# A change to a kernel

A Trainium2 kernel in Tile. Each change is traced through the code before it is run; then its result is given, and at the end why.

## The inputs

From the reference program:

~~~python
D_MODEL = 1024
BATCH = 1
SEQ = 256
DEPTH = 1
D_MIX = D_MODEL
N_GROUPS = 4
GROUP_W = D_MIX // N_GROUPS
A_HEADS = 4
A_QK_DIM = GROUP_W // A_HEADS // 2
A_V_DIM = 2 * A_QK_DIM
B_HEADS = 4
B_HEAD_DIM = GROUP_W // B_HEADS
MOBA_BLOCK = 256
MOBA_TOPK = 3
C_HEADS = 4
C_V_DIM = GROUP_W // C_HEADS
C_K_DIM = C_V_DIM // 2
GLA_RANK = 16
GLA_TAU = 16.0
GLA_CHUNK = 64
D_WIDTH = GROUP_W
D_BLOCKS = 4
D_BLOCK_DIM = D_WIDTH // D_BLOCKS
CONV_W = 4
LRU_C = 8.0
N_EXPERTS = 32
TOP_K = 4
D_FF = D_MODEL
SWIGLU_ALPHA = 1.702
SWIGLU_LIMIT = 7.0
MOE_BLOCK = 128
Q_BLOCK = 128
EPS = 1e-6
A_Q = A_HEADS * 2 * A_QK_DIM
A_K = A_HEADS * 2 * A_QK_DIM
A_V = A_HEADS * A_V_DIM
B_Q = GROUP_W
B_K = GROUP_W
B_V = GROUP_W
C_Q = C_HEADS * C_K_DIM
C_K = C_HEADS * C_K_DIM
C_V = C_HEADS * C_V_DIM
C_G = GLA_RANK
C_R = C_HEADS * C_V_DIM
D_X = D_WIDTH
D_G = D_WIDTH
D_IN = A_Q + A_K + A_V + B_Q + B_K + B_V + C_Q + C_K + C_V + C_G + C_R + D_X + D_G
DEPTH_2 = 2
SSD_EXPAND = 2
def setup_inputs(seed=0):
    out = dict(first_inputs(seed))
    for name, value in second_inputs(seed + 1).items():
        if name != "x":
            out[name + "_2"] = value
    return out
def setup_inputs(seed=0):
    import zlib
    import numpy as np
    out = dict(_drawn_inputs(seed))
    spreads = {}
    factors = {'a_q_gain': 4.051,
     'a_k_gain': 4.673,
     'a_lam_k1': 3.68,
     'a_lam_q2': 200.0,
     'a_out_gain': 3.04,
     'b_q_gain': 8.0,
     'b_k_gain': 8.0,
     'c_b_g': 3.78,
     'c_out_gain': 4.027,
     'd_conv_b': 2.675,
     'd_b_a': 30.257,
     'd_b_x': 8.0,
     'router_b': 2.974,
     'exp_b_up': 8.0,
     'exp_b_down': 8.0,
     'ffn1_post_g_2': 3.593,
     'mix_post_g_2': 2.726,
     'ssd_d_2': 4.616,
     'ssd_norm_g_2': 3.051,
     's5_lambda_re_2': 64.0,
     's5_lambda_im_2': 24.496,
     's5_b_re_2': 34.368,
     's5_b_im_2': 35.064,
     's5_c_re_2': 34.488,
     's5_c_im_2': 34.488,
     's5_log_step_2': 25.68,
     'ffn2_pre_g_2': 4.119,
     'ffn2_post_g_2': 16.505}
    for name, (base, spread) in spreads.items():
        noise = np.random.default_rng([zlib.crc32(name.encode()), seed]).standard_normal(out[name].shape)
        drawn = base * np.exp(spread * noise) if base else spread * noise
        out[name] = __import__('jax').numpy.asarray(drawn.astype(out[name].dtype))
    for name, factor in factors.items():
        out[name] = (out[name] * factor).astype(out[name].dtype)
    return out
~~~

## The kernel

This version passes the check below. Parts that the changes do not touch are left out, as marked.

~~~python
import math
from contextlib import ExitStack, contextmanager
import numpy as np
import concourse.bacc as bacc
import concourse.bass as bass
import concourse.tile as tile
from concourse import mybir
from concourse.bass_utils import run_bass_kernel_spmd
F32 = mybir.dt.float32
F32R = mybir.dt.float32r
I32 = mybir.dt.int32
AF = mybir.ActivationFunctionType
ALU = mybir.AluOpType
P = 128
T = 256
KD = 8
EPS = 1e-6
def dram_ap(t, offset, dims):
    return bass.AP(tensor=t.tensor, offset=t.offset + offset, ap=[list(d) for d in dims])
# ... lines 20 to 23 left out
        self.tiles = tiles
# ... lines 25 to 33 left out
        self.count, self.table = 0, None
# ... lines 35 to 56 left out
    def written(self, a, by=None):
# ... lines 58 to 64 left out
    def mark(self, a, end, by=None):
# ... lines 66 to 95 left out
class Engine:
    def __init__(self, engine, cost, clocks):
        self.engine, self.cost, self.clocks, self.clock = engine, cost, clocks, 0.0
    def __getattr__(self, name):
        f, c = getattr(self.engine, name), self.clocks
        def call(out, *args, **kw):
# ... lines 102 to 116 left out
            c.count += 1
# ... lines 118 to 123 left out
class Thread:
    def __init__(self, gen, ready, lab, small):
        self.gen, self.wait, self.done, self.ready, self.lab, self.small = gen, 0, False, ready, lab, small
    def step(self):
        if self.done:
            return
        try:
            r = next(self.gen)
            self.wait = r or 0
        except StopIteration:
            self.done = True
class Core:
    EARLY, SOON, MORE, POOL, ACT, PLAIN, LEAN = 0.7, 0.0, 2.0, 2.0, 1.0, -2.0, 0.5
# ... lines 137 to 147 stand in the diff
        self.nc, self.tc, self.a, self.o, self.voff = nc, tc, ins, outs, off
        pool = lambda name, **k: ctx.enter_context(tc.tile_pool(name=name, bufs=1, **k))
        self.sb, self.ps_pool = pool("sb"), pool("ps", space=bass.MemoryType.PSUM)
# ... lines 151 to 153 left out
        self.srcs, self.keys, self.order = [], [], []
        self.raws, self.halves, self.uses, self.rings = {}, {}, {}, {}
        self.room = dict(raw=self.NRAW, ps=8)
        self.du = self.sh = self.sl = self.uh = 0
# ... lines 158 to 163 left out
    def phase(self, raws, halves, n4, n2, n1, end):
        self.end, self.last = end, sum(u < end for u in self.order)
        self.NRAWX = self.room["rawx"] = raws
        self.room.update(p4=n4, p2=n2, ps=8)
        self.NHALF, self.NP4, self.NP2, self.NP1 = halves, n4, n2, n1
        with self.tc.tile_pool(name=f"pages{n4}", bufs=1) as self.pages:
            yield
        self.pages = None
    def t(self, shape, tag, bufs=1, dt=F32):
        self.n += 1
        pool = self.sb if tag in self.KEEP or self.pages is None else self.mid if tag in self.MID else self.pages
        tile = pool.tile(list(shape), dt, name=f"{self.lab}_{tag}_{self.n}", tag=tag, bufs=bufs)
        self.nc.reuse(tile, self.rings.setdefault((id(pool), tag), []), bufs)
        return tile
    def p4(self, shape, dt=F32):
        return self.t(shape, "p4", self.NP4, dt)
    def p2(self, shape, dt=F32):
        return self.t(shape, "p2", self.NP2, dt)
    def p1(self, shape=(P, T), dt=F32):
        return self.t(shape, "p1", self.NP1, dt)
    def fm(self, n=2, dt=F32):
        return FM([self.p4([P, 4, T], dt) for _ in range(n)])
    def psum(self):
        self.n += 1
        tile = self.ps_pool.tile([P, 512], F32, name=f"{self.lab}_ps_{self.n}", tag="ps", bufs=8)
        self.nc.reuse(tile, self.rings.setdefault("ps", []), 8)
        return tile
    def scratch(self, shape, tag):
        self.n += 1
        return self.dr.tile(list(shape), F32, name=f"{tag}_{self.n}", tag=f"{tag}_{self.n}")
    def vec(self, name):
        off, n = self.voff[name]
        return self.vecs[:, off:off + n]
    def consts(self):
        nc = self.nc
        q = nc.gpsimd
        self.ident = self.t([P, P], "ident")
        q.memset(self.ident, 1.0)
        q.affine_select(self.ident, self.ident, pattern=[[1, P]], base=0, channel_multiplier=-1, compare_op=ALU.is_equal, fill=0.0)
        self.causal = self.t([P, P], "causal")
        q.memset(self.causal, 1.0)
        q.affine_select(self.causal, self.causal, pattern=[[1, P]], base=0, channel_multiplier=-1, compare_op=ALU.is_ge, fill=0.0)
        for name, val, shape in (("ones_d", 1.0 / 1024.0, [P, P]), ("ones_g", 1.0 / 512.0, [P, P]), ("eps", EPS, [P, 1]), ("one", 1.0, [P, 1]),
                                 ("one32", 1.0, [32, P])):
            t = self.t(shape, name)
# ... lines 209 to 216 stand in the diff
        for key, src, *use in items:
            self.keys.append(key)
            self.srcs.append(src)
            if use:
                self.uses[len(self.keys) - 1] = use[0]
# ... lines 222 to 228 stand in the diff
            tag = "rawx" if own else "raw"
            self.room[tag] -= 1
            raw = self.t([P, 2048], tag, self.NRAWX if own else self.NRAW)
            self.nc.sync.dma_start(raw, self.srcs[self.du])
            self.raws[self.du] = raw, tag
            self.du += 1
    def load_to(self, unit):
        self.load()
        while self.du <= unit:
# ... lines 238 to 247 left out
    def use_up(self, unit):
        while self.uses and min(self.uses) <= unit:
# ... lines 250 to 254 left out
    def half_tag(self):
        own = self.sh < 2 * self.last and self.sh % self.NHALF >= 4
        return ("x", self.NHALF - 4, self.pages) if own else ("", 4, self.sb)
# ... lines 258 to 285 left out
    def split_high(self):
        u, i = self.order[self.sh // 2], self.sh % 2
        self.load_to(u)
        x, n, _ = self.half_tag()
# ... lines 290 to 305 left out
    def half(self, key, held=1):
# ... lines 307 to 312 left out
    def spawn(self, gen, wait=0, small=False):
        c = self.nc
        th = Thread(gen, c.end if self.stepping else c.tensor.clock, self.lab, small)
        th.wait = wait
        self.threads.insert(sum(t.small for t in self.threads) if small else len(self.threads), th)
        return th
# ... lines 319 to 331 left out
        lab, now, self.later = self.lab, self.later, []
# ... lines 333 to 339 left out
        self.lab = lab
# ... lines 341 to 345 left out
        c, lab = self.nc, self.lab
        n, c.end, self.stepping, self.lab = c.count, 0.0, True, th.lab
        th.step()
        th.lab, self.lab, self.stepping = self.lab, lab, False
# ... lines 350 to 354 left out
    def tick(self, budget):
        if self.static:
            self.due()
            for th in list(self.threads):
                th.wait -= th.wait > 0
                while not th.done and not th.wait:
# ... lines 361 to 391 left out
    def finish(self, *ths):
        self.rounds(lambda: all(th.done for th in ths), ths)
# ... lines 394 to 398 left out
    def need(self, **n):
        lab = self.lab
        while not self.has(n):
            yield 1
        self.take(n)
        self.lab = lab
# ... lines 405 to 408 left out
    def give(self, **n):
        for k, m in n.items():
            self.room[k] += m
# ... lines 412 to 418 left out
        self.nc.scalar.activation(r, ps, AF.Abs_reciprocal_sqrt, bias=self.eps)
# ... lines 420 to 423 left out
        v.scalar_tensor_tensor(t, ps, EPS, r, op0=ALU.add, op1=ALU.mult)
# ... lines 425 to 428 left out
    def either(self, n, *ins):
        ready = max([self.nc.written(a) for a in ins], default=0.0)
        return self.v if max(self.v.clock, ready) + n * 0.00104 <= max(self.q.clock, ready) + n * 0.00215 else self.q
# ... lines 432 to 444 left out
        self.grab(p2=1)
# ... lines 446 to 450 left out
        self.grab(ps=1)
        return self.psum()
    def mean(self, sqs, ones):
        ps = self.psum()[:, :T]
# ... lines 455 to 457 left out
    def unit_mm(self, key, x, ps, ms=(0, 1)):
# ... lines 459 to 465 left out
class Block2(Core):
# ... lines 467 to 482 left out
    def mixer_units(self, l):
        wi = self.a["win2"]
# ... lines 485 to 498 left out
        ps = self.psum()
        for _ in range(2 * n):
# ... lines 501 to 504 left out
        self.lab = "bnd"
# ... lines 506 to 528 left out
        self.grab(p4=4)
# ... lines 530 to 557 left out
        self.grab(ps=1)
# ... lines 559 to 570 left out
        self.lab = "close"
        banks, sqs = fin
        sqs.append(self.square1(banks[3][:, T:]))
        self.grab(ps=1, p2=4)
# ... lines 575 to 587 left out
    def ffn(self, l, x, banks, gpost, gpre):
        nc, v = self.nc, self.v
        lead, xu, rstd = self.boundary(x, banks, gpost, gpre, "gu")
        self.lab = "ffn"
# ... lines 592 to 627 left out
        acc += [self.bank() for _ in range(4)]
        for i in range(1, 11):
            for j in (2 * i, 2 * i + 1):
                ps = up(j)
                ths.append(self.defer(lambda j=j, ps=ps: act(j, ps)))
            down(i - 1)
        self.give(p4=4)
        self.finish(*ths)
        self.warm_rsqrt(acts[21][0].bitcast(F32))
        ws = [self.half(("dn", 10), i + 1) for i in range(2)]
# ... lines 638 to 644 left out
    def cmul(self, orr, oi, ar, ai, br, bi, t1, t2, v=None):
        v = v or self.either(t1.free_size() * 6)
        v.tensor_mul(t1, ar, br)
        v.tensor_mul(t2, ai, bi)
        yield
        v.tensor_sub(orr, t1, t2)
        v.tensor_mul(t1, ar, bi)
        yield
# ... lines 653 to 665 stand in the diff
        q.dma_start(lr, a["s5_lr"][l])
# ... lines 667 to 687 stand in the diff
        v.tensor_scalar(kk, ph, 1.0 / (2 * math.pi), 12582912.0, op0=ALU.mult, op1=ALU.add)
        v.tensor_scalar_add(kk, kk, -12582912.0)
        c1 = 6.28125
# ... lines 691 to 695 left out
        v.tensor_scalar(ph, ph, pi, -pi, op0=ALU.min, op1=ALU.max)
        th, ex, em, rho = (sm() for _ in range(4))
        yield 1
# ... lines 699 to 704 stand in the diff
        self.lab = "s5b"
        v.tensor_mul(s2, s2, s2)
        v.tensor_scalar(cs, s2, -2.0, 1.0, op0=ALU.mult, op1=ALU.add)
# ... lines 708 to 715 left out
        v.tensor_scalar_add(rho, em, 1.0)
        x1, x2 = kk, n2
        pr, pim = [sm() for _ in range(4)], [sm() for _ in range(4)]
# ... lines 719 to 725 stand in the diff
        v.tensor_mul(den, lr, lr)
        v.tensor_mul(x1, li, li)
        v.tensor_add(den, den, x1)
# ... lines 729 to 845 stand in the diff
            for g in range(2):
                rows = slice(g * 64, g * 64 + 64)
                for ri in range(2):
                    nc.sync.dma_start(LT[ri][rows], dram_ap(ld, ((ri * 2 + g) * 4 * NP + hf * H) * 64, [[NP * 64, 4], [0, 16], [1, H * 64]]))
                    nc.sync.dma_start(BT[ri][rows], dram_ap(a["s5_bt"], (((l * 2 + ri) * 2 + g) * 16 * NP + hf * H) * 64,
                                                            [[0, 4], [NP * 64, 16], [1, H * 64]]))
                for j in range(4):
                    r0 = g * 64 + j * 16
                    nc.sync.dma_start(tp[r0:r0 + 16], dram_ap(kd, hf * H * 32 * 112 + g * 16 * 112 + (3 - j) * 16,
                                                              [[112, 16], [32 * 112, H], [1, 64]]))
# ... lines 856 to 871 stand in the diff
        v, q = self.v, self.q
        while "win" not in s5:
            yield 1
        E, win = s5["E"], s5["win"]
        u2, z = [], []
        self.lab = "s5i"
        for hf in range(2):
            u = self.p4([P, H, 64])
            for g in range(2):
                for j in range(4):
                    r0 = g * 64 + j * 16
                    nc.sync.dma_start(u[r0:r0 + 16], dram_ap(ud, (hf * 512 + g * 16) * T + j * 64, [[T, 16], [32 * T, H], [1, 64]]))
            u2.append(u)
        yield 3
        z = win
        def mm_in(b):
            hf, b4 = divmod(b, 4)
            ps = self.psum().rearrange("p (r a c) -> p r a c", r=2, a=4)
            for i in range(4):
                p = b4 * 4 + i
                for ri in range(2):
                    for g in range(2):
                        rows = slice(g * 64, g * 64 + 64)
                        nc.tensor.matmul(ps[rows, ri, i], win[hf][ri][rows, p], u2[hf][rows, p], start=True, stop=True,
                                         skip_group_check=True)
            return ps
        self.lab = "s5i"
        yield from self.need(ps=1)
        nxt, late = mm_in(0), None
        yield 1
        for b in range(8):
            self.lab = "s5i"
            hf, b4 = divmod(b, 4)
# ... lines 905 to 910 left out
            pp = slice(b4 * 4, b4 * 4 + 4)
            er, ei = E[hf][0][:, pp], E[hf][1][:, pp]
            tmp = self.p2([P, 2, 4, 64])
            t1, t2 = tmp[:, 0], tmp[:, 1]
# ... lines 915 to 929 left out
            if b4 % 2 == 1:
                yield from self.need(p2=1)
                self.lab = "s5i"
                pp = slice(b4 * 4 - 4, b4 * 4 + 4)
# ... lines 934 to 946 left out
                er, ei = E[hf][0][:, pp, c], E[hf][1][:, pp, c]
# ... lines 948 to 960 left out
        self.give(p2=2, p4=4)
        yd = self.scratch([1024, T], "yd")
        for hf in range(2):
            self.lab = "s5o"
            y5 = u2[hf]
            for b in range(2):
# ... lines 967 to 969 left out
                for i in range(8):
                    p = b * 8 + i
                    for step in range(3):
                        for g in range(2):
                            rows = slice(g * 64, g * 64 + 64)
# ... lines 975 to 993 left out
        self.lab = "s5o"
        yf = self.fm()
        for hf in range(2):
            nc.sync.dma_start(yf.tiles[hf], yd[hf * 512:hf * 512 + 512].rearrange("(k p) t -> p k t", p=P))
        yield 3
        self.lab = "s5o"
        res.update(y=(self.fm(dt=F32R), self.fm(dt=F32R)))
# ... lines 1001 to 1004 left out
        self.give(p4=2)
    def ssd_steps(self, l, dps, r, res):
        nc, a, v = self.nc, self.a, self.v
        self.lab = "dt"
# ... lines 1009 to 1012 left out
        self.give(ps=1)
# ... lines 1014 to 1036 left out
        yield from self.need(ps=1)
        self.lab = "dt"
# ... lines 1039 to 1048 left out
        self.give(ps=1)
# ... lines 1050 to 1055 left out
        res.update(tok=tok, dd=dd, acd=acd)
    def ssd_group(self, l, g, xg, zg, res, ybr, there):
# ... lines 1058 to 1061 left out
        yield from self.need(p4=4 + self.SPARE, ps=3)
        self.give(p4=self.SPARE)
        self.lab = "ssd"
# ... lines 1065 to 1084 left out
        self.lab = "ssd"
# ... lines 1086 to 1089 left out
        X = self.p4([P, 2, 8, 64])
# ... lines 1091 to 1096 left out
        self.give(ps=1)
# ... lines 1098 to 1100 left out
        yield from self.need(p2=2, ps=1)
        self.lab = "ssd"
# ... lines 1103 to 1127 left out
        self.lab = "ssd"
        st = self.p2([P, 8, 64])
        nc.scalar.copy(st, sps.rearrange("p (h q) -> p h q", h=8))
        self.give(ps=1)
        yield 1
        self.lab = "ssd"
# ... lines 1134 to 1156 left out
        self.give(p4=5, p2=2)
        yield 1
        yield from self.need(p2=2)
        self.lab = "ssd"
# ... lines 1161 to 1164 left out
        self.lab = "ssd"
        self.give(p2=1)
        yield from self.need(ps=1)
        ms = self.mean([sq], self.ones_g)
        self.give(p2=1)
        yield 1
        self.lab = "ssd"
        r = self.rstd(ms)
        self.give(ps=1)
# ... lines 1174 to 1180 left out
        yield from self.need(p4=2)
        self.lab = "ssd"
# ... lines 1183 to 1186 left out
        self.give(p4=1)
# ... lines 1188 to 1192 left out
        self.lab = "u5"
# ... lines 1194 to 1248 left out
        self.give(p4=4)
# ... lines 1250 to 1310 left out
        self.give(p4=4)
# ... lines 1312 to 1335 left out
        self.give(p4=4)
# ... lines 1337 to 1346 left out
        self.give(p4=4)
        self.finish(*groups)
        self.give(p4=1)
        self.grab(p4=4)
# ... lines 1351 to 1373 left out
        self.give(p4=12)
# ... lines 1375 to 1396 left out
        self.give(p4=4)
# ... lines 1398 to 1401 left out
        s5, build = first or self.s5_start(0)
# ... lines 1403 to 1413 left out
        s5 = {}
# ... lines 1415 to 1419 left out
class Kernel(Block2):
# ... lines 1421 to 1430 left out
    PA, PB, PC = 0, 3, 2
# ... lines 1432 to 1435 left out
        win = [((n, 0), a["win1"][i]) for n, i in self.WIN]
# ... lines 1437 to 1447 left out
    WIN = [("cqk", 6), ("cv", 7), ("cr", 8), ("aq", 0), ("ak", 1), ("av", 2), ("dx", 9), ("dg", 10), ("bq", 3), ("bk", 4), ("bv", 5)]
# ... lines 1449 to 1469 left out
        v.tensor_reduce(self.four, f3, axis=mybir.AxisListType.X, op=ALU.add)
# ... lines 1471 to 1495 left out
        lab, self.lab = self.lab, "ada"
# ... lines 1497 to 1511 left out
        self.lab = lab
# ... lines 1513 to 1534 left out
        lab = self.lab
# ... lines 1536 to 1541 left out
        yield from self.need(ps=2)
# ... lines 1543 to 1550 left out
        self.lab = lab
        rs = []
        for ps in pss:
# ... lines 1554 to 1557 left out
        for x, ps, r, gain, out in zip(xs, pss, rs, gains, outs):
# ... lines 1559 to 1566 left out
        lab = self.lab
        yield
        self.lab = lab
# ... lines 1570 to 1610 left out
        lab = self.lab
        yield from self.need(ps=3)
        self.lab = lab
# ... lines 1614 to 1626 left out
        self.lab = lab
        res = []
        for pr in range(2):
# ... lines 1630 to 1640 left out
        lab = self.lab
        o, sq = self.p2([P, 2, T]), self.p2([P, 2, T])
        for i, ps in enumerate(pss):
# ... lines 1644 to 1646 left out
        self.lab = lab
# ... lines 1648 to 1651 left out
        self.lab = lab
# ... lines 1653 to 1656 left out
        self.give(ps=3)
# ... lines 1658 to 1669 left out
        self.lab = "aa"
# ... lines 1671 to 1674 left out
        self.lab = "aa"
# ... lines 1676 to 1716 left out
        self.lab = "aa"
        yield from self.out_norm(oa, og, [(y[0][i], y[1][i]) for i in range(2)])
    def attn_b(self, qk, vb, y):
        nc, v = self.nc, self.v
        self.lab = "ab"
        qn, kn = self.p2([P, 2, T]), self.p2([P, 2, T])
        yield from self.headnorm(qk, (self.vec("bqg"), self.vec("bkg")), self.blk64, (qn, kn))
        self.lab = "ab"
        wb, mx, sc = {}, {}, 64 ** -0.5
        yield from self.need(ps=4)
        self.lab = "ab"
        ps = {j: self.scores(qn, kn, 4, 64, j) for j in (1, 0)}
# ... lines 1729 to 1743 left out
        self.lab = "ab"
        ob = yield from self.attn_av(wb, vb)
        for pr in range(2):
# ... lines 1747 to 1750 left out
        self.give(ps=3)
    def gla(self, qk, vc, gl, wg2, rg, y):
        nc, v, q = self.nc, self.v, self.q
        yield from self.need(ps=1)
        self.lab = "gla"
# ... lines 1756 to 1760 left out
        self.give(ps=1)
        yield from self.log1pexp(gy, ge, gu, gw_)
        self.lab = "gla"
        v.scalar_tensor_tensor(gy, gy, 0.0, gw_, op0=ALU.min, op1=ALU.subtract)
        v.tensor_scalar_mul(gy, gy, 1.0 / 16.0)
        seg, bc = self.p1(), self.p1()
        q.memset(seg, 1.0)
        q.memset(seg.rearrange("p (c t) -> p c t", c=4)[:, :, 0:1], 0.0)
        v.tensor_tensor_scan(bc, seg, gy, 0.0, op0=ALU.mult, op1=ALU.add)
# ... lines 1770 to 1773 left out
        eb, kd = self.p1(), self.p1()
# ... lines 1775 to 1781 left out
        self.lab = "gla"
# ... lines 1783 to 1839 left out
        yield from self.need(ps=2)
        self.lab = "gla"
        kps = self.psum()
# ... lines 1843 to 1857 left out
        self.lab = "gla"
# ... lines 1859 to 1861 left out
        self.give(ps=2)
# ... lines 1863 to 1865 left out
        yield from self.need(ps=3)
        self.lab = "gla"
        res = []
        for pr in range(2):
            ps = self.psum()[:, :T]
            for hh in range(2):
# ... lines 1872 to 1877 left out
                for c in range(1, 4):
                    nc.tensor.matmul(o[:, c * 64:c * 64 + 64], st[rows, c - 1], qin[rows, c * 64:c * 64 + 64], start=False, stop=c == 3,
                                     skip_group_check=True, tile_position=(hd * 32, hh * 64))
            res.append(ps)
        yield 1
        self.lab = "gla"
        yield from self.out_norm(res, self.vec("cog"), [(y[0][4 + i], y[1][4 + i]) for i in range(2)], rg[0])
    def lru(self, dx, dg, y):
        nc, v, q = self.nc, self.v, self.q
        self.lab = "lru"
# ... lines 1888 to 1902 left out
        self.lab = "lru"
        v.tensor_copy(sc_[:, 0:2], lam)
        yield from self.log1pexp(sc_[:, 0:2], sc_[:, 2:4], sc_[:, 4:6], sc_[:, 6:8])
        self.lab = "lru"
        v.scalar_tensor_tensor(sc_[:, 0:2], sc_[:, 0:2], 0.0, sc_[:, 6:8], op0=ALU.min, op1=ALU.subtract)
        v.tensor_scalar_mul(sc_[:, 0:2], sc_[:, 0:2], 4.0)
        yield from self.need(ps=2)
        self.lab = "lru"
        gates = []
        for m in range(2):
            ps = self.psum()
            for w in range(2):
                for b in range(2):
                    rows = slice(b * 64, b * 64 + 64)
# ... lines 1917 to 1920 left out
        for m in range(2):
            L, ig = self.p1(), self.p1()
# ... lines 1923 to 1925 left out
        self.give(ps=2)
        yield 1
        e2s = []
        for m in range(2):
            self.lab = "lru"
            L, ig = st[m]
# ... lines 1932 to 1972 left out
        self.lab = "mix"
# ... lines 1974 to 2019 left out
        def to_sb(name, ps, func=AF.Copy, scale=1.0):
# ... lines 2021 to 2036 left out
        for j, (n, _) in enumerate(self.WIN):
# ... lines 2038 to 2112 left out
    def route(self, lps, meanwhile):
        nc, v = self.nc, self.nc.vector
        NE, NP = self.NE, self.NE // 2
        self.lab = "route"
# ... lines 2117 to 2120 left out
        one = self.t([P, NE], "one_e")
# ... lines 2122 to 2151 left out
        self.lab = "route"
# ... lines 2153 to 2160 left out
        cnt, key, pos, side, irow, junk = (row(f"ro{i}") for i in range(6))
# ... lines 2162 to 2165 left out
        v.tensor_reduce(pos, cmp, axis=mybir.AxisListType.X, op=ALU.add)
        v.tensor_scalar(side, pos, NP - 0.5, None, op0=ALU.is_gt)
        v.tensor_scalar(junk, pos, -1.0, NE - 1.0, op0=ALU.mult, op1=ALU.add)
        v.tensor_tensor(irow, pos, junk, op=ALU.min)
        v.scalar_tensor_tensor(pos, irow, 2.0, side, op0=ALU.mult, op1=ALU.add)
        cols = self.t([P, 2], "qcol")
        v.scalar_tensor_tensor(junk, pos, 1.0, self.four, op0=ALU.mult, op1=ALU.mult, accum_out=cols[:, 0:1])
        v.scalar_tensor_tensor(junk, cnt, 1.0, self.four, op0=ALU.mult, op1=ALU.mult, accum_out=cols[:, 1:2])
# ... lines 2174 to 2223 left out
    def route_rest(self):
        v = self.v
        NE, NP = self.NE, self.NE // 2
        caps = self.caps
        over, m8 = self.t([P, NP, 2], "over"), self.t([P, 8], "om8")
# ... lines 2229 to 2237 left out
        self.rd = self.scratch([P, 2, 2, NE], "rd")
        self.rgd = self.scratch([P, 2, NE], "rgd")
        self.nc.gpsimd.dma_start(self.rd, ro)
        self.nc.gpsimd.dma_start(self.rgd, self.sgate.rearrange("p t s i -> p t (s i)"))
    def moe_bias(self, raw):
        nc = self.nc
        self.lab = "ebias"
        hl = self.p4([P, 1024], F32R)
        nc.scalar.copy(hl, raw)
        for r in (32, 96):
            self.q.tensor_sub(hl[r:r + 32], raw[r:r + 32], hl[r:r + 32].bitcast(F32))
        self.bias = hl
    def moe(self, x, ms):
        nc, a = self.nc, self.a
        v = self.v
        NE, NP = self.NE, self.NE // 2
# ... lines 2254 to 2260 stand in the diff
        for p in range(NP):
            stages.append(("up", p, 1))
            if p + 1 < NP:
                stages.append(("up", p + 1, 0))
            stages.append(("down", p, 0))
# ... lines 2266 to 2286 left out
        raw, bd = self.p4([P, 1024]), self.p4([96, 1024])
# ... lines 2288 to 2313 left out
        def prep(p):
# ... lines 2315 to 2325 left out
            tmp = self.p1([P, P])
# ... lines 2327 to 2349 left out
        def gemm(label, p, bank, x, first):
# ... lines 2351 to 2353 left out
            for k in range(KD):
                j = done[0]
                w, c = places[j], k % 2 * 1024
                for g in range(2):
                    cc = slice(c + g * 512, c + g * 512 + 512)
                    for i in range(4):
                        rows = slice(i * 32, i * 32 + 32)
                        m = w[:, i // 3, cc] if i else w[:, bass.ds(s["src"], 1), cc].rearrange("p o c -> p (o c)")
                        mm(bank[g][rows], x(k)[:, rows], m, start=first and k == 0, stop=k == KD - 1, skip_group_check=True,
                           tile_position=(0, i * 32))
# ... lines 2364 to 2400 left out
        def scatter(p, bank):
# ... lines 2402 to 2407 left out
            for m in range(KD):
                self.lab = "scat"
                mm(acc[m // 2][:, (m % 2) * T:(m % 2 + 1) * T], y[:, m * P:(m + 1) * P], s["pT"], start=False, stop=p == NP - 1,
                   skip_group_check=True)
# ... lines 2412 to 2414 left out
        def down(p):
            self.lab = "down"
            bank = [self.psum() for _ in range(2)]
            s = S[p]
            gemm("down", p, bank, lambda k: s["at", k // 4][:, k % 4], True)
            th = self.spawn(scatter(p, bank))
            th.step()
            return th
        def lower_bias():
            self.lab = "moe"
            g3, gT, b3, ps = self.p1([P, 2, 96]), self.p1([96, T], F32R), self.p4([96, 1024], F32R), self.psum()
            v.tensor_copy(g3.rearrange("p t (r e) -> p t r e", r=3), self.gate[:, :, None, :].to_broadcast([P, 2, 3, NE]))
# ... lines 2427 to 2430 left out
            for t in range(2):
                nc.tensor.transpose(ps[:96, t * P:(t + 1) * P], g3[:, t], self.ident)
# ... lines 2433 to 2435 left out
            v.tensor_sub(gT[64:], ps[64:96, :T], gT[64:].bitcast(F32))
            yield 1
            self.lab = "moe"
# ... lines 2439 to 2444 stand in the diff
        self.budget = None
        up(0, 0)
        lb = self.spawn(lower_bias())
        for p in range(NP):
            last = p + 1 == NP
            if not last:
                pr = self.spawn(prep(p + 1), self.PB)
            ac = up(p, 1)
# ... lines 2453 to 2467 stand in the diff
            for _ in range(2):
                self.split_low(self.q)
        self.finish(sc)
        self.busy_pe(self.DM3)
        g2 = self.mod[:, 40:48]
        self.static = False
        for k in range(KD):
            v.scalar_tensor_tensor(x[:, k], acc[k // 2][:, (k % 2) * T:(k % 2 + 1) * T], g2[:, k:k + 1], x[:, k], op0=ALU.mult, op1=ALU.add)
        if self.sl < self.sh:
            self.split_low(v)
# ... lines 2478 to 2484 stand in the diff
        mm = nc.tensor.matmul
        for blk in range(2):
            with self.tc.For_i(0, 32, 1) as e:
                ex = nc.values_load(self.eorder[0:1, bass.ds(e, 1)], engines=[mybir.EngineType.SP], min_val=0, max_val=31,
                                    skip_runtime_bounds_check_because="a place in a permutation of 32")
                one = lambda t, *ix: t[(bass.ds(ex, 1),) + ix]
# ... lines 2491 to 2497 left out
                for t in range(2):
                    nc.tensor.transpose(ps[:, t * P:(t + 1) * P], pm[:, t], self.ident)
                for t in range(2):
                    mm(ps[:, T:T + 1], pm[:, t], rg[:, 1, t:t + 1], start=t == 0, stop=t == 1, skip_group_check=True)
# ... lines 2502 to 2506 left out
                for b in range(2):
                    ps = self.psum()
                    for k in range(4):
                        kk = b * 4 + k
                        for t in range(2):
                            mm(ps[:, k * P:(k + 1) * P], hT[t][:, kk * P:(kk + 1) * P], pm[:, t], start=t == 0, stop=t == 1,
                               skip_group_check=True)
# ... lines 2514 to 2518 left out
                def gemm(wname, ix, lhs, bank):
                    for u in range(4):
                        for i in range(2):
                            raw = self.p4([P, 1024])
# ... lines 2523 to 2552 left out
def host_block2(d):
    f = lambda n: np.asarray(d[n + "_2"])
    c = np.ascontiguousarray
    out, vecs, off = {}, [], {}
# ... lines 2557 to 2563 left out
    L = 2
# ... lines 2565 to 2596 left out
def host_block1(d, vecs, off):
# ... lines 2598 to 2616 left out
    def rows(w):
        return w.reshape(8, P, 256).transpose(1, 0, 2).reshape(P, 2048)
    cqk = np.concatenate([p["cq"], p["ck"]], 1)
    out["win1"] = c(np.stack([pair(p["aq"]), pair(p["ak"]), rows(p["av"]), pair(p["bq"]), pair(p["bk"]), rows(p["bv"]),
                              pair(cqk), rows(p["cv"]), pair(p["cr"]), pair(p["dx"]), pair(p["dg"])]))
# ... lines 2622 to 2639 left out
def emit(nc, tc, ctx, ins, outs, off, mode="full"):
    k = Kernel(nc, tc, ctx, ins, outs, off)
    ctx.enter_context(tc.manual_schedule())
    x = k.t([P, KD, T], "h")
# ... lines 2644 to 2650 stand in the diff
        with k.block("first"):
            with k.phase(2, 4, 13, 15, 30, n1):
                k.ada_load()
# ... lines 2654 to 2657 left out
            if mode != "mix1":
                with k.phase(0, 4, k.NP42, k.NP22, k.NP12, n1):
                    k.moe(x, ms)
    if mode in ("full", "l1", "b2"):
        if mode != "full":
            k.consts()
        with k.block("second"), k.phase(0, 4, 26, 7, 12, len(k.keys)):
# ... lines 2665 to 2668 left out
def build(arrays, off):
    nc = bacc.Bacc("TRN2", target_bir_lowering=False, num_devices=1)
    ins = {n: nc.dram_tensor(n, v.shape, mybir.dt.from_np(v.dtype), kind="ExternalInput").ap() for n, v in arrays.items()}
    out = nc.dram_tensor("out", (P, KD, T), F32, kind="ExternalOutput").ap()
    with tile.TileContext(nc) as tc, ExitStack() as ctx:
        emit(nc, tc, ctx, ins, dict(out=out), off)
    return nc
def kernel(**d):
    arrays, vecs, off = host_block2(d)
    arrays.update(host_block1(d, vecs, off))
# ... lines 2679 to 2683 left out
~~~

## The check

Each version is built for the chip and then run in the instruction-level simulator with its race detector on. The run must end, and the outputs must be finite and agree with the reference within bounds. A version can fail by a data race, a semaphore race, a deadlock, NaN or inf, wrong values, a read of memory that it has not written, or a refusal by the build. The simulator fills memory that was never written with NaN and refuses most reads of bytes that still belong to an earlier tile. Tile gives a tile its slot at its first write; tiles of one tag take their slots in the order in which the code first writes them, while other ready work may be reordered; a deadlock over slots is found when the kernel is built.

## Change 1, to the kernel above

~~~diff
--- before.py
+++ after.py
@@ -137,11 +137,11 @@
     static = False
     FINE, LATE = 2, 1.0
     stepping = False
-    KEEP = ("raw", "whi", "wlo", "ident", "causal", "ones_d", "ones_g", "eps", "one", "one32", "junk", "ident64", "vecs")
+    KEEP = ("raw", "whi", "wlo", "ident", "causal", "ones_d", "ones_g", "eps", "one", "one32", "junk", "id16", "s5_r4", "vecs")
     MID = ("iota", "four", "group", "upper", "ones", "mod", "adaA", "rw", "rb")
     NRAW = 3
     LENT = ()
-    pages, hold = None, False
+    pages, stop = None, 1 << 30
     lab = "k"
     def __init__(self, nc, tc, ctx, ins, outs, off):
         nc = Clocks(nc)
@@ -209,8 +209,8 @@
             nc.vector.memset(t, val)
             setattr(self, name, t)
         self.junk = self.t([P, 1], "junk")
-        self.ident64 = self.t([P, 64], "ident64")
-        nc.vector.tensor_add(self.ident64, self.ident[:, :64], self.ident[:, 64:])
+        self.id16 = self.t([P, 16], "id16")
+        nc.vector.tensor_reduce(self.id16, self.ident.rearrange("p (a e) -> p e a", e=16), axis=mybir.AxisListType.X, op=ALU.add)
         self.vecs = self.t(self.a["vecs"].shape, "vecs")
         q.dma_start(self.vecs, self.a["vecs"])
     def enqueue(self, items):
@@ -222,7 +222,7 @@
             else:
                 self.order.append(len(self.keys) - 1)
     def load(self):
-        while self.du < len(self.srcs) and not self.hold:
+        while self.du < min(len(self.srcs), self.stop):
             own = self.room["rawx"] and self.du < self.end
             if not own and not self.room["raw"]:
                 break
@@ -653,13 +653,16 @@
         v.tensor_mul(t2, ai, br)
         v.tensor_add(oi, t1, t2)
         yield
-    def s5_build(self, l, res):
+    def s5_pre(self, l):
         nc, a = self.nc, self.a
         NP, H = 32, 16
         q, v = self.q, self.v
+        count = iter(range(99))
+        t4 = lambda shape: self.t(shape, ("whi", "wlo")[next(count) % 2], 4)
+        t8 = lambda shape: self.t(shape, "raw", self.NRAW)
+        cmul = lambda *p: self.cmul(*p, v=v)
         self.lab = "s5b"
-        yield from self.need(p4=3)
-        small = self.p4([P, 32, NP])
+        small = t4([P, 32, NP])
         free = iter(range(32))
         sm = lambda: small[:, next(free)]
         lr, li, stp, al, ph, kk, sn, s2, cs, nn, n2 = (sm() for _ in range(11))
@@ -667,21 +670,21 @@
         q.dma_start(li, a["s5_li"][l])
         for g in range(2):
             q.dma_start(stp[g * 64:(g + 1) * 64], dram_ap(a["s5_ls"], l * 64 + g, [[0, 64], [2, NP]]))
-        G0 = self.p4([P, 2, NP, 16])
+        G0 = t4([P, 2, NP, 16])
         q.dma_start(G0[:, 0], a["s5_cr"][l])
         q.dma_start(G0[:, 1], a["s5_ci"][l])
-        Bn = self.p4([P, 2, NP, 16])
+        Bn = t4([P, 2, NP, 16])
         q.dma_start(Bn[:, 0], a["s5_br"][l])
         q.dma_start(Bn[:, 1], a["s5_bi"][l])
-        dsk = self.t([P, NP], "s5_dsk")
-        for g in range(2):
-            q.dma_start(dsk[g * 64:g * 64 + 64], dram_ap(a["s5_d"], (l * 2 + g) * 16 * NP, [[0, 4], [NP, 16], [1, NP]]))
-        yield 4
+        dsk = self.t([P, 8], "s5_dsk")
+        for b in range(4):
+            q.dma_start(dsk[b * 32:b * 32 + 32], dram_ap(a["s5_d"], l * 1024 + b, [[NP, 32], [4, 8], [1, 1]]).rearrange("p a o -> p (a o)"))
+        yield 8
         self.lab = "s5b"
         v.tensor_scalar_mul(G0[:, 1], G0[:, 1], -1.0)
         v.tensor_scalar_min(lr, lr, -1e-4)
         nc.scalar.activation(stp, stp, AF.Exp)
-        yield 1
+        yield 2
         self.lab = "s5b"
         v.tensor_mul(al, lr, stp)
         v.tensor_mul(ph, li, stp)
@@ -699,6 +702,7 @@
         nc.scalar.activation(ex, al, AF.Exp)
         yield 2
         nc.scalar.activation(th, al, AF.Tanh, scale=0.5)
+        yield 2
         nc.scalar.activation(sn, ph, AF.Sin)
         nc.scalar.activation(s2, ph, AF.Sin, scale=0.5)
         yield 2
@@ -719,7 +723,7 @@
         v.tensor_mul(pr[0], rho, cs)
         v.tensor_mul(pim[0], rho, sn)
         for k, (x, y) in ((1, (0, 0)), (2, (1, 0)), (3, (1, 1))):
-            yield from self.cmul(pr[k], pim[k], pr[x], pim[x], pr[y], pim[y], x1, x2)
+            yield from cmul(pr[k], pim[k], pr[x], pim[x], pr[y], pim[y], x1, x2)
         nr, den = al, nn
         v.tensor_mul(nr, em, cs)
         v.scalar_tensor_tensor(nr, s2, -2.0, nr, op0=ALU.mult, op1=ALU.add)
@@ -729,117 +733,131 @@
         yield
         v.reciprocal(den, den)
         v.tensor_scalar_mul(li, li, -1.0)
-        L = self.t([P, 2, 4, NP], "s5_L")
+        self.lab = "s5b"
+        L = t4([P, 2, 4, NP])
         qr, qi = L[:, 0, 3], L[:, 1, 3]
-        yield from self.cmul(qr, qi, nr, pim[0], lr, li, x1, x2)
+        yield from cmul(qr, qi, nr, pim[0], lr, li, x1, x2)
         v.tensor_mul(qr, qr, den)
         v.tensor_mul(qi, qi, den)
         for j in range(3):
-            yield from self.cmul(L[:, 0, j], L[:, 1, j], pr[2 - j], pim[2 - j], qr, qi, x1, x2)
+            yield from cmul(L[:, 0, j], L[:, 1, j], pr[2 - j], pim[2 - j], qr, qi, x1, x2)
+        yield 2
         self.lab = "s5b"
         ld = self.scratch([2, 2, 4, NP, 64], "ld")
-        yield 2
-        yield from self.need(ps=1, p4=4)
-        self.lab = "s5b"
         lps = self.psum()
-        lt = self.p1([P, 2, P])
+        lt = t4([P, 2, P])
         for ri in range(2):
             nc.tensor.transpose(lps[:, ri * P:(ri + 1) * P], L[:, ri].rearrange("p j n -> p (j n)"), self.ident)
-        G = [(self.p4([P, H, 4, 16]), self.p4([P, H, 4, 16])) for _ in range(2)]
-        for hf in range(2):
-            pp = slice(hf * H, hf * H + H)
-            cr, nci = G0[:, 0, pp], G0[:, 1, pp]
-            for k in range(4):
-                yield from self.need(p2=1)
-                self.lab = "s5b"
-                tmp = self.p2([P, 2, H, 16])
-                t1, t2 = tmp[:, 0], tmp[:, 1]
-                br = pr[k][:, pp, None].to_broadcast([P, H, 16])
-                bi = pim[k][:, pp, None].to_broadcast([P, H, 16])
-                e = self.either(6 * H * 16)
-                e.tensor_mul(t1, cr, br)
-                e.tensor_mul(t2, nci, bi)
-                e.tensor_add(G[hf][0][:, :, k], t1, t2)
-                e.tensor_mul(t1, nci, br)
-                e.tensor_mul(t2, cr, bi)
-                e.tensor_sub(G[hf][1][:, :, k], t1, t2)
-                self.give(p2=1)
-                yield
         yield 1
         self.lab = "s5b"
         v.tensor_copy(lt, lps[:, :T].rearrange("p (r c) -> p r c", r=2))
-        self.give(ps=1)
         for ri in range(2):
-            nc.sync.dma_start(dram_ap(ld, ri * 2 * 4 * NP * 64, [[64, P], [4 * NP * 64, 2], [1, 64]]), lt[:, ri].rearrange("p (g n) -> p g n", g=2))
-        yield from self.need(p4=3)
-        BB = self.p4([P, NP, 32]), self.p4([P, NP, 32])
+            q.dma_start(dram_ap(ld, ri * 2 * 4 * NP * 64, [[64, P], [4 * NP * 64, 2], [1, 64]]), lt[:, ri].rearrange("p (g n) -> p g n", g=2))
+        BB = t4([P, NP, 32]), t4([P, NP, 32])
         for b in BB:
-            v.memset(b, 0.0)
-        yield
+            q.memset(b, 0.0)
+        yield 2
         for g in range(2):
+            self.lab = "s5b"
             rows = slice(g * 64, g * 64 + 64)
             bc = lambda x: x[rows, :, None].to_broadcast([64, NP, 16])
             dst = [b[rows, :, g * 16:g * 16 + 16] for b in BB]
-            tmp = self.p4([P, 2, NP, 16])
-            yield from self.cmul(dst[0], dst[1], Bn[rows, 0], Bn[rows, 1], bc(qr), bc(qi), tmp[rows, 0], tmp[rows, 1])
-        self.give(p4=2)
+            tmp = t4([P, 2, NP, 16])
+            yield from cmul(dst[0], dst[1], Bn[rows, 0], Bn[rows, 1], bc(qr), bc(qi), tmp[rows, 0], tmp[rows, 1])
+        gd = self.scratch([2, P, 2048], "gd")
+        kt = t4([P, 8, 112])
+        q.memset(kt[:, :, 0:48], 0.0)
+        for hf in range(2):
+            self.lab = "s5b"
+            G = t8([P, 2, H, 4, 16])
+            pp = slice(hf * H, hf * H + H)
+            cr, nci = G0[:, 0, pp], G0[:, 1, pp]
+            tmp = t4([P, 2, 2, H, 16])
+            for k in range(4):
+                self.lab = "s5b"
+                t1, t2 = tmp[:, k % 2, 0], tmp[:, k % 2, 1]
+                br = pr[k][:, pp, None].to_broadcast([P, H, 16])
+                bi = pim[k][:, pp, None].to_broadcast([P, H, 16])
+                v.tensor_mul(t1, cr, br)
+                v.tensor_mul(t2, nci, bi)
+                yield
+                v.tensor_add(G[:, 0, :, k], t1, t2)
+                v.tensor_mul(t1, nci, br)
+                yield
+                v.tensor_mul(t2, cr, bi)
+                v.tensor_sub(G[:, 1, :, k], t1, t2)
+                yield
+            yield 1
+            self.lab = "s5b"
+            q.dma_start(gd[hf], G.rearrange("p r h k c -> p (r h k c)"))
+            kps = self.psum()[:, :T].rearrange("p (a c) -> p a c", c=64)
+            for i in range(H):
+                p = hf * H + i
+                o = kps[32 * (p % 4):32 * (p % 4) + 32, i // 4]
+                for ri in range(2):
+                    nc.tensor.matmul(o[:, 0:16], BB[ri][:, p], G0[:, ri, p], start=ri == 0, stop=ri == 1, skip_group_check=True,
+                                     tile_position=(0, 32 * (p % 4)))
+                for ri in range(2):
+                    nc.tensor.matmul(o[:, 16:64], BB[ri][:, p], G[:, ri, i, 0:3].rearrange("p k c -> p (k c)"),
+                                     start=ri == 0, stop=ri == 1, skip_group_check=True, tile_position=(0, 32 * (p % 4)))
+            yield 1
+            v.tensor_copy(kt[:, hf * 4:hf * 4 + 4, 48:112], kps)
         self.lab = "s5b"
+        tmp = t4([P, 8, 16])
+        v.tensor_tensor(tmp, self.id16[:, None, :].to_broadcast([P, 8, 16]), dsk[:, :, None].to_broadcast([P, 8, 16]), op=ALU.mult)
+        v.tensor_add(kt[:, :, 48:64], kt[:, :, 48:64], tmp)
+        kd = self.scratch([8, P, 112], "kd")
+        q.dma_start(kd.rearrange("a p c -> p a c"), kt)
         r4 = self.t([P, NP], "s5_r4", 2)
         v.tensor_mul(r4, rho, rho)
         v.tensor_mul(r4, r4, r4)
         ur, ui, wr, wi = cs, sn, ph, ex
         for _ in range(2):
-            yield from self.cmul(wr, wi, ur, ui, ur, ui, x1, x2)
+            yield from cmul(wr, wi, ur, ui, ur, ui, x1, x2)
             ur, ui, wr, wi = wr, wi, ur, ui
-        yield from self.need(p4=5)
         self.lab = "s5b"
-        E = [(self.p4([P, H, 64]), self.p4([P, H, 64])) for _ in range(2)]
-        for er, ei in E:
-            v.memset(er[:, :, 0:1], 1.0)
-            v.memset(ei[:, :, 0:1], 0.0)
+        ed = self.scratch([2, P, 2048], "ed")
+        E = [t8([P, 2, H, 64]) for _ in range(2)]
+        for e in E:
+            v.memset(e[:, 0, :, 0:1], 1.0)
+            v.memset(e[:, 1, :, 0:1], 0.0)
         m = 1
         while m < 64:
             for hf in range(2):
-                er, ei = E[hf]
+                self.lab = "s5b"
+                er, ei = E[hf][:, 0], E[hf][:, 1]
                 bc = lambda x: x[:, hf * H:hf * H + H, None].to_broadcast([P, H, m])
-                tmp = self.p4([P, 1024])
+                tmp = t4([P, 1024])
                 t1, t2 = (tmp[:, i * 512:i * 512 + H * m].rearrange("p (a b) -> p a b", b=m) for i in range(2))
-                yield from self.cmul(er[:, :, m:2 * m], ei[:, :, m:2 * m], er[:, :, :m], ei[:, :, :m], bc(ur), bc(ui), t1, t2)
+                yield from cmul(er[:, :, m:2 * m], ei[:, :, m:2 * m], er[:, :, :m], ei[:, :, :m], bc(ur), bc(ui), t1, t2)
             m *= 2
             if m < 64:
-                yield from self.cmul(wr, wi, ur, ui, ur, ui, x1, x2)
+                yield from cmul(wr, wi, ur, ui, ur, ui, x1, x2)
                 ur, ui, wr, wi = wr, wi, ur, ui
-        self.give(p4=2)
-        yield from self.need(ps=1)
         self.lab = "s5b"
-        kps = self.psum().rearrange("p (a c) -> p a c", c=64)
-        for p in range(NP):
-            o = kps[32 * (p % 4):32 * (p % 4) + 32, p // 4]
-            hf, ph_ = divmod(p, H)
+        for hf in range(2):
+            q.dma_start(ed[hf], E[hf].rearrange("p r h m -> p (r h m)"))
+        self.s5_made[l] = dict(ld=ld, gd=gd, kd=kd, ed=ed, r4=r4)
+    def s5_build(self, l, res):
+        nc, a = self.nc, self.a
+        NP, H = 32, 16
+        made = self.s5_made[l]
+        ld, kd = made["ld"], made["kd"]
+        self.lab = "s5b"
+        yield from self.need(p4=8)
+        self.lab = "s5b"
+        G = [[self.p4([P, H, 4, 16]) for _ in range(2)] for _ in range(2)]
+        E = [[self.p4([P, H, 64]) for _ in range(2)] for _ in range(2)]
+        for hf in range(2):
             for ri in range(2):
-                nc.tensor.matmul(o[:, 0:16], BB[ri][:, p], G0[:, ri, p], start=ri == 0, stop=ri == 1, skip_group_check=True,
-                                 tile_position=(0, 32 * (p % 4)))
-            for ri in range(2):
-                nc.tensor.matmul(o[:, 16:64], BB[ri][:, p], G[hf][ri][:, ph_, 0:3].rearrange("p k c -> p (k c)"),
-                                 start=ri == 0, stop=ri == 1, skip_group_check=True, tile_position=(0, 32 * (p % 4)))
-            if p % 4 == 3:
-                yield 1 if p == NP - 1 or p % 16 == 15 else 0
-                self.lab = "s5b"
-        self.give(p4=3)
-        yield from self.need(p4=1)
-        kt = self.p4([P, 8, 112])
-        v.memset(kt[:, :, 0:48], 0.0)
-        v.tensor_copy(kt[:, :, 48:112], kps)
-        self.give(ps=1)
-        kd = self.scratch([8, P, 112], "kd")
-        nc.sync.dma_start(kd.rearrange("a p c -> p a c"), kt)
-        self.give(p4=1)
+                half = slice(ri * 1024, ri * 1024 + 1024)
+                nc.sync.dma_start(E[hf][ri].rearrange("p h m -> p (h m)"), made["ed"][hf, :, half])
+                nc.sync.dma_start(G[hf][ri].rearrange("p h k c -> p (h k c)"), made["gd"][hf, :, half])
         toep, win = [], []
-        yield 4
         for hf in range(2):
+            yield 1
+            yield from self.need(p4=8)
             self.lab = "s5b"
-            pp = slice(hf * H, hf * H + H)
-            yield from self.need(p4=8)
             tp = self.p4([P, H, 64])
             LT = self.p4([P, H, 64]), self.p4([P, H, 64])
             BT = self.p4([P, H, 64]), self.p4([P, H, 64])
@@ -856,16 +874,12 @@
             yield 3
             self.lab = "s5b"
             wr, wi, tmp = (self.p4([P, H, 64]) for _ in range(3))
-            e = self.either(2 * H * 64, tp)
-            e.tensor_mul(tmp, self.ident64[:, None, :].to_broadcast([P, H, 64]), dsk[:, pp, None].to_broadcast([P, H, 64]))
-            e.tensor_add(tp, tp, tmp)
-            w = wr, wi
             for _ in self.cmul(wr, wi, LT[0], LT[1], BT[0], BT[1], wi, tmp):
                 yield
             self.give(p4=3 if hf else 5)
             toep.append(tp)
-            win.append(w)
-        res.update(win=win, toep=toep, G=G, E=E, r4=r4)
+            win.append((wr, wi))
+        res.update(win=win, toep=toep, G=G, E=E, r4=made["r4"])
     def s5_run(self, s5, ud, res):
         nc = self.nc
         H = 16
@@ -2254,7 +2268,7 @@
         mm = nc.tensor.matmul
         SP, PE = [mybir.EngineType.SP], [mybir.EngineType.PE]
         self.lab = "moe"
-        self.static, self.hold = True, True
+        self.static = True
         for n in self.MIX:
             delattr(self, n)
         stages = [("up", 0, 0)]
@@ -2439,6 +2453,11 @@
             acc.extend(self.psum() for _ in range(4))
             for m in range(KD):
                 mm(acc[m // 2][:, (m % 2) * T:(m % 2 + 1) * T], b3[:, m * P:(m + 1) * P], gT, start=m % 2 == 0, stop=False, skip_group_check=True)
+        def matrices():
+            self.s5_made = {}
+            for l in range(2):
+                for r in self.s5_pre(l):
+                    yield max(r or 0, 1)
         acc = []
         for _ in prep(0):
             pass
@@ -2453,15 +2472,16 @@
             if not p:
                 self.finish(lb)
                 self.route_rest()
+                s5 = self.spawn(matrices())
             if not last:
                 self.finish(pr)
                 up(p + 1, 0)
             self.finish(ac)
             self.settle()
             sc = down(p)
-        self.hold = False
+        self.finish(s5)
+        self.stop = 1 << 30
         self.load()
-        self.hold = True
         if self.uh // 2 < len(self.order):
             while self.sh < self.uh + 3:
                 self.split_high()
@@ -2478,7 +2498,6 @@
         big = nc.values_load(self.left, min_val=0, max_val=T)
         with self.tc.If(big > 0):
             self.overflow(x, hT, g2)
-        self.hold = False
     def overflow(self, x, hT, g2):
         nc, a = self.nc, self.a
         v = nc.vector
@@ -2644,7 +2663,7 @@
     nc.sync.dma_start(x, ins["x"])
     if mode in ("full", "mix1", "b1"):
         k.enqueue(k.block1_units())
-        n1 = len(k.keys)
+        n1 = k.stop = len(k.keys)
     if mode in ("full", "l1", "b2"):
         k.enqueue(k.block2_units(1 if mode == "l1" else 2))
     if mode in ("full", "mix1", "b1"):
~~~

### Trace

1. Hunks in order.
 - Class constants: `KEEP` gains "id16" and "s5_r4" and loses "ident64"; `hold` becomes `stop = 1 << 30`.
 - `consts`: `id16` [P,16] replaces `ident64` [P,64].
 - `load`: bounded by `min(len(self.srcs), self.stop)`.
 - `s5_build` is split. `s5_pre(l)` computes with tiles of tags whi/wlo (4 each) and raw (3), three PSUM tiles, and DRAM scratch `ld`, `gd`, `kd`, `ed`. The new `s5_build` loads G and E back into eight p4 tiles and builds LT, BT and toep.
 - The D term moves from `tp` into `kt`; `s5_dsk` becomes [P,8].
 - `moe`: `hold` goes; thread `matrices` is spawned at p = 0 and finished before `stop` is lifted.
 - `emit`: `n1 = k.stop = len(k.keys)`.

2. Do the borrowed whi/wlo tiles fit four slots each? `t4` alternates, starting with whi.
 - whi: small, Bn, lt, BB[1], then tmp for g=1. That fifth tile needs a slot. `small` lives to the end, and Bn and BB[1] are in use. `lt` was last read by the two `ld` DMAs, issued earlier, so its slot becomes free.
 - wlo: G0, L, BB[0], tmp for g=0, then kt. The g=0 tmp is finished; L is last read by the g=1 cmul.
 - Next, whi tmp for hf=0 follows the ends of Bn and the g=1 tmp. wlo tmp for hf=1 sees G0, BB[0] and kt live. The D tmp is whi; the twelve E tmps alternate, with at most `small` and a draining kt beside them.
 - For l=1 the new `small` is the next tile in the alternation, while all of l=0's are near their end. No tile waits on one whose last use is written later.

3. Raw slots, three. G(hf=0), G(hf=1), E[0], then E[1] as the fourth, which takes G(hf=0)'s slot after its `gd` DMA and 32 matmul reads. Two E tiles stay live together. For l=1 the G tiles follow the same way.

4. Could the weight loader hold raw or whi slots at the same time? `t8` does not decrement `room["raw"]`. The loader's `while self.du < min(len(self.srcs), self.stop)` with `stop` = n1 keeps second-block units out of raw throughout block one, and a half cannot be split from a unit that was not loaded. `self.finish(s5)` precedes `self.stop = 1 << 30` and `self.load()`. The look-ahead in `tick` and the loop in `load_to` are left out, so whether they respect an unloaded unit is not visible.

5. Tile sizes in fp32 elements: small 32·32 = 1024; G0 and Bn 2·32·16 = 1024; kt 8·112 = 896; tmp 2·2·16·16 = 1024; raw 2·16·64 = 2048, equal to the loader's [P, 2048]. `small` hands out 11 + 4 + 8 = 23 of 32 columns. The SBUF change in sb is 64 − 256 + 256 bytes; growth is negligible.

6. Is the D term in the same place? Before, `tp` row g·64+j·16+e received D at column j·16+e. `tp` reads kd at column (3−j)·16 + c, so c = j·16+e is kd column 48+e. Now `kt[:, :, 48:64]` receives `id16`·`dsk`. `id16[p,e]` sums ident over a at column a·16+e, that is 1 where p mod 16 = e. Row r of block b and column a read `l*1024 + b + 32*r + 4*a`. With r = g·16+e and pair 4a+b this is (l·2+g)·512 + e·32 + pair, the old address. kt partition 32·(p%4)+g·16+e and column p//4 agree. The value matches.

7. The source `[[NP, 32], [4, 8], [1, 1]]` is rearranged by "p a o -> p (a o)". Merging a unit dim is also done by the passing `rearrange("p o c -> p (o c)")` in `gemm`, though there the unit dim is the outer one. That makes this an open but small question. A last step of 4 costs one descriptor per element, 32·8 per DMA; the passing `s5_ls` DMA likewise steps by 2.

8. kd matmuls: for hf=1, i=5, p=21: quadrant 32·1, column block i//4 = 1, kt columns 4..7 for hf=1, so a=5 = 21//4. Correct. Two groups share a bank and quadrant, each opening with `start=ri == 0`. The Trainium skill's PSUM page says a first matmul clears the bits of the whole bank in the quadrants written, not the data; each group is finished before the next opens, so sums survive. kt columns 0:48 are memset and 48:112 copied for both halves before the `kd` DMA, so nothing unwritten is stored.

9. Round trip. `gd[hf]` holds "(r h k c)": ri occupies 1024 elements, and the load takes `half = slice(ri * 1024, ...)` into [P,H,4,16]. `ed` is alike. E columns double 1→64 with 0 seeded, so all are written. Stores go out on gpsimd and loads on sync. The Trainium skill states that one DMA does not order another; the completion wait is needed. These are tiles of the DRAM pool, and Tile tracks their write-to-read dependencies, as for the old `kd` and `ld`.

10. p4 accounting: the old build kept 3+4+3−2+5−2−3+1−1 = 8 before the hf loop. The new one takes `need(p4=8)`, for G and E. The give counts after it are unchanged, so `s5_run`'s returns balance.

11. PSUM in the expert phase: is there a bank for `lps` and `kps`? `acc` holds four after `finish(lb)`. `up` and `down` use pairs, `down` visibly two. A pair awaiting scatter plus an up pair makes eight. A ninth tile's first write on PE would wait for a bank whose reader is emitted slightly later on another engine. `lps` and `kps` themselves are read by `v.tensor_copy` one tick on, and that copy needs only PE work already issued. A cycle would need a bank's reader to sit behind a later PE result. The bodies of `up`, `prep` and `scatter` are left out, so the exact peak is not countable; no printed line closes a cycle.

12. Thread life: `matrices` sets `self.s5_made` and fills both layers before `finish(s5)` returns; `s5_build` reads it in the second block. r4 is in sb with two slots, one per layer, so it survives closing the pages. `s5_dsk` sits in pages and is used only during this phase. No printed line still uses `ident64` or `hold`. `yield max(r or 0, 1)` keeps every step at least a tick, and `s5_pre` has no `need` that could stall it.

13. Operands: GpSimd does memsets and DMAs on SBUF only; PSUM is read by Vector. In the g=1 cmul all operands start at partition 64, one quadrant.

14. Weighing: no certain fault was found. The riskiest new accesses are the PSUM banks of step 11 and the borrowed raw/whi slots; the latter are closed by `self.du < min(len(self.srcs), self.stop)` and `self.finish(s5)`. The forecast is a pass, with a slot deadlock at build as the main alternative.

Verdict before the run: it passes the check (chance of passing: 68 in 100).

### Result

The version passed the check. It also gave the right result on a Trainium2 chip.

## Why change 1 passed

A near version deadlocked:

~~~text
DeadlockException: Deadlock detected!
Tile s5b_raw_581_3397 (needed by I-3410, InstTensorTensor from kernel.py::118) is waiting for a slot of tag 'raw' of pool 'sb' (bufs=3); all of that tag's slots are held by ada_raw_349_1840, wo1_raw_348_1831, wo1_raw_357_1902.
Tile down_place_593_3505 (needed by I-3506, InstDMACopy from kernel.py::118) is waiting for a slot of tag 'place' of pool 'pages9' (bufs=4); all of that tag's slots are held by down_place_590_3476, up_place_578_3391, up_place_583_3420, up_place_584_3443.
If the tiles on a line above must be live at the same time, raise bufs= for their tag or give some of them another tag.
  line 2701, in kernel: nc = build(arrays, off)
[cut]
~~~

From that version to this one:

~~~diff
--- before.py
+++ after.py
@@ -142,5 +142,5 @@
     NRAW = 3
     LENT = ()
-    pages, hold = None, False
+    pages, stop = None, 1 << 30
     lab = "k"
     def __init__(self, nc, tc, ctx, ins, outs, off):
@@ -223,5 +223,5 @@
                 self.order.append(len(self.keys) - 1)
     def load(self):
-        while self.du < len(self.srcs) and not self.hold:
+        while self.du < min(len(self.srcs), self.stop):
             own = self.room["rawx"] and self.du < self.end
             if not own and not self.room["raw"]:
@@ -2269,5 +2269,5 @@
         SP, PE = [mybir.EngineType.SP], [mybir.EngineType.PE]
         self.lab = "moe"
-        self.static, self.hold = True, True
+        self.static = True
         for n in self.MIX:
             delattr(self, n)
@@ -2481,7 +2481,6 @@
             sc = down(p)
         self.finish(s5)
-        self.hold = False
+        self.stop = 1 << 30
         self.load()
-        self.hold = True
         if self.uh // 2 < len(self.order):
             while self.sh < self.uh + 3:
@@ -2500,5 +2499,4 @@
         with self.tc.If(big > 0):
             self.overflow(x, hT, g2)
-        self.hold = False
     def overflow(self, x, hT, g2):
         nc, a = self.nc, self.a
@@ -2666,5 +2664,5 @@
     if mode in ("full", "mix1", "b1"):
         k.enqueue(k.block1_units())
-        n1 = len(k.keys)
+        n1 = k.stop = len(k.keys)
     if mode in ("full", "l1", "b2"):
         k.enqueue(k.block2_units(1 if mode == "l1" else 2))
~~~

The weak place is the borrowing of "raw" slots. `t8 = lambda shape: self.t(shape, "raw", self.NRAW)` takes them while the experts run, without touching `room["raw"]`. Only three slots exist, and the weight loader fills the same tag.

Two lines close it: `while self.du < min(len(self.srcs), self.stop)` and `n1 = k.stop = len(k.keys)`. No second-block unit enters "raw" until `self.finish(s5)` has passed and `self.stop = 1 << 30` is set.

The near version stopped loading only at `self.static, self.hold = True, True`, when the experts began. Earlier, loading could run past n1. Its message shows `s5b_raw_581_3397` waiting while `ada_raw_349_1840`, `wo1_raw_348_1831` and `wo1_raw_357_1902` hold all three slots. The prefixes are the label current at the load, not the unit; likely all three are second-block units loaded ahead. Their split is written after `self.finish(s5)`, so the slots cannot free first. The 'place' line is likely a consequence.

The rule, from the message and the code: under `tc.manual_schedule()`, the slots that a borrower needs in a tag must not be held by tiles whose last use is written later, on an engine whose earlier work waits for the borrower. `hold` was harmless in the older kernel because nothing else took "raw" during the experts.

The trace in hindsight. Step 4 decided it, naming the loader bound and the order of `self.finish(s5)`.

- Step 2, "For l=1 the new `small` is the next tile in the alternation": false. `count = iter(range(99))` restarts in each call. One call makes 25 `t4` tiles, so the last is whi, and the next `small` is whi again.
- Step 8, "Two groups share a bank and quadrant": false. Each `kps` has four pairs per quadrant and two groups per pair, so eight, run one after another; its conclusion holds.

The pass settles step 4's look-ahead, step 7's rearrange and step 11's bank peak for this build. Steps 4 and 11 rested on left-out lines; step 9's dependency tracking is borne out by the clean race check.

To carry over. When a side computation borrows the slots of a prefetch tag, check that the prefetcher was bounded before it could load units whose last use is written after the borrower ends. Stopping it when the borrower's phase begins leaves earlier loads in the slots.
